# A change to a kernel

A Trainium2 kernel in raw Bass. Each change is traced through the code before it is run; then its result is given, and at the end why.

## The inputs

From the reference program:

~~~python
D_MODEL = 1024
BATCH = 1
SEQ = 256
DEPTH = 2
D_INNER = 2 * D_MODEL
D_MLSTM = D_INNER // 2
D_RET = D_INNER - D_MLSTM
N_HEADS_MLSTM = 4
N_HEADS_RET = 4
HD_M = D_MLSTM // N_HEADS_MLSTM
HD_R = D_RET // N_HEADS_RET
CONV_K = 4
CHUNK = 64
EPS = 1e-6
ROPE_BASE = 10000.0
D_IN_PROJ = 5 * D_MLSTM + 2 * N_HEADS_MLSTM + 4 * D_RET
N_PREV_CHUNKS = 8
BAND = (N_PREV_CHUNKS + 1) * CHUNK
BAND_PAD = N_PREV_CHUNKS * CHUNK
D_CONV = D_MODEL // 2
D_ATT = D_MODEL - D_CONV
D_MIX = D_CONV + D_ATT
HEAD_DIM = 64
N_HEADS = D_ATT // HEAD_DIM
CONV_WIDTH = 31
MAX_REL = 128
N_REL = 2 * MAX_REL + 1
D_IN_COLS = 2 * D_CONV + 3 * D_ATT
D_FF_DENSE = 2816
N_EXPERTS = 8
TOP_K = 2
D_FF_EXPERT = 3584
N_DENSE = (DEPTH + 1) // 2
N_MOE = DEPTH // 2
NEG_INF = -1e30
_drawn_inputs = setup_inputs
def setup_inputs(seed=0):
    out = dict(first_inputs(seed))
    for name, value in second_inputs(seed + 1).items():
        if name != "x":
            out[name + "_2"] = value
    return out
def setup_inputs(seed=0):
    import zlib
    import numpy as np
    out = dict(_drawn_inputs(seed))
    spreads = {}
    factors = {'norm_g': 3.784,
     'conv_b': 8.0,
     'b_igate': 64.0,
     'gn_m': 8.0,
     'gn_r': 5.732,
     'norm_mix_g_2': 5.961,
     'norm_ffn_g_2': 3.507,
     'conv_b_2': 6.891,
     'conv_ln_g_2': 5.942,
     'conv_ln_b_2': 6.975,
     'q_norm_g_2': 8.0,
     'k_norm_g_2': 6.651,
     'moe_b_router_2': 26.604}
    for name, (base, spread) in spreads.items():
        noise = np.random.default_rng([zlib.crc32(name.encode()), seed]).standard_normal(out[name].shape)
        drawn = base * np.exp(spread * noise) if base else spread * noise
        out[name] = __import__('jax').numpy.asarray(drawn.astype(out[name].dtype))
    for name, factor in factors.items():
        out[name] = (out[name] * factor).astype(out[name].dtype)
    return out
~~~

## The kernel

This version passes the check below. Parts that the changes do not touch are left out, as marked.

~~~python
import concourse.bass as bass
from concourse import mybir
from contextlib import ExitStack
import numpy as np
F32 = mybir.dt.float32
F32R = mybir.dt.float32r
I32 = mybir.dt.int32
ACT = mybir.ActivationFunctionType
ALU = mybir.AluOpType
AX = mybir.AxisListType
P = 128
S = 256
D = 1024
KD = D // P
L = 2
H = 4
HD = 256
D_INNER = 2048
D_MLSTM = 1024
D_RET = 1024
NPAIR = H // 2
CONV_K = 4
# ... lines 23 to 27 left out
CW = 31
# ... lines 29 to 33 left out
GROUP = 32
# ... lines 35 to 46 left out
C_HBC = C_HSUM + CT * NH2
# ... lines 48 to 51 left out
UW = 2048
RAW = 6
HALF = 3
# ... lines 55 to 59 left out
ADA_START, ADA_TURN, ADA_MIX, ADA_FF = 8, (9, 6), (6, 4), 24
MIX_ADA_FROM = (14, 20)
A_L0 = ADA_START
A_L1 = A_L0 + NPAIR * ADA_TURN[0]
A_MIX0 = A_L1 + NPAIR * ADA_TURN[1]
A_FF = A_MIX0 + ADA_MIX[0]
A_MIX1 = A_FF + ADA_FF
HEAD_UNITS = 9
# ... lines 68 to 79 left out
UNIT_L1 = H * HEAD_UNITS + OUT1_UNITS
UNIT_L2 = MIX_UNITS + OUT2_UNITS
S_B1 = 0
S_B2 = L * UNIT_L1
S_FF = S_B2 + UNIT_L2
S_B3 = S_FF + FF_UNITS + DOWN_UNITS
S_MOE = S_B3 + UNIT_L2
# ... lines 87 to 93 stand in the diff
SHIFT = {0: 0, 1: 72, 3: 24, 4: 48, 5: 96, 6: 120}
ROWS1_LOADED = 16 * 6 * L
ROWS_LOADED = 16 * (11 * L + 1)
BEFORE_QACC = 2 * D_INNER // P * S + 2 * S + 4 * (CONV_K - 1 + S)
# ... lines 98 to 101 left out
class Unit:
    def __init__(self, n, turn=0, per=0):
        self.n, self.turn, self.per = n, turn, per
    def count(self, k=1):
        return self.turn * self.per + (self.n + k) if self.per else self.n + k
    def free(self, k=1):
        return self.count(k + FREE0)
    def done(self, k=1):
        return self.count(k + DONE0)
    @property
    def raw(self):
        return self.n % HALF if self.n < S_MOE else MOE_SLOTS[(self.n - S_MOE) % RAW]
    @property
    def loads(self):
        slots = HALF if self.n < S_MOE else RAW
        if self.n < S_MOE:
            first = self.n // HALF
        else:
            first = (self.n - S_MOE) // RAW + ((S_MOE + HALF - 1 - self.raw) // HALF if self.raw < HALF else ADA_UNITS // HALF - sum(HALF + i % HALF == self.raw for i in ADA_SPARE))
        return self.turn * (16 * self.per // slots) + (16 * first + 16) if self.per else 16 * first + 16
    @property
    def hl(self):
        return self.n % HL
    @property
    def bank(self):
        return self.n % 2
    def plus(self, k):
        return Unit(self.n + k, self.turn, self.per)
class Ada:
    def __init__(self, n, first):
        self.n, self.col = n, 2 * (n - first)
# ... lines 133 to 139 stand in the diff
    @property
    def loads(self):
        return 16 * (self.n // HALF + 1 - sum(i < self.n and i % HALF == self.n % HALF for i in ADA_SPARE))
def ada_l0(pair):
    at = [(0, 0, pair * 2 + (8 + i)) for i in range(2)] + [(0, 1, pair * 6 + i) for i in range(6)] + [(1, 0, pair)]
    first = A_L0 + pair * ADA_TURN[0]
    return [(Ada(first + i, first),) + a for i, a in enumerate(at)]
# ... lines 147 to 153 left out
def ada_beside_ff(j):
    return j - j // 4 if j >= 0 and j % 4 != 3 and j - j // 4 < ADA_FF else None
# ... lines 156 to 162 stand in the diff
class Chain:
    def __init__(self, eng, sem):
        self.eng, self.sem, self.n, self.turn, self.per = eng, sem, 0, 0, 0
    def __call__(self, ins):
        self.mark(ins)
        self.wait()
    def mark(self, ins):
        ins.then_inc(self.sem, 1)
        self.n += 1
    def wait(self, back=0):
# ... lines 173 to 180 left out
def two_block_model(nc, x, positions, consts, c, w_ada, b_ada, norm_g, w_in, conv_w, conv_b, b_igate, b_fgate,
# ... lines 182 to 185 left out
    with ctx:
        def sb(name, shape, dt=F32, stack=ctx):
            return stack.enter_context(nc.sbuf_tensor(name, shape, dt))
        def sem(name):
            return ctx.enter_context(nc.semaphore(name))
        raw = sb("raw", [P, RAW, UW])
# ... lines 192 to 195 left out
        hhi = sb("hhi", [P, KD, S], F32R)
        hlo = sb("hlo", [P, KD, S], F32R)
        cst = sb("cst", [P, C_BEFORE])
        ones = sb("ones", [P, S])
# ... lines 200 to 202 left out
        par1 = sb("par1", [P, L, P])
        par2 = sb("par2", [P, L, P])
        taps2 = sb("taps2", [P, L, P])
        cact = sb("cact", [P, 2, KD])
# ... lines 207 to 213 stand in the diff
        b1 = ExitStack()
        yhi = sb("yhi", [P, D_INNER // P, S], F32R, b1)
# ... lines 216 to 223 left out
        osig = sb("osig", [P, 2, S], F32, b1)
        zsil = sb("zsil", [P, 2, S], F32, b1)
        bcs = sb("bcs", [P, 2, S], F32, b1)
# ... lines 227 to 239 left out
        g_i, g_f, g_tmp, g_lf, g_b, g_a, g_max, g_em = [x[0:H, i, j] for x in (rot,) for i in range(2) for j in range(2)] + \
# ... lines 241 to 247 left out
        sb("before_qk", [P, BEFORE_QACC + 8 * S], F32, bt)
# ... lines 249 to 251 left out
        posi = sb("posi", [P, S], I32, bt)
        bt.close()
        by = ExitStack()
        sb("before_ylo", [P, D_INNER // P * S], F32, by)
# ... lines 256 to 262 stand in the diff
        zpad = sb("zpad", [P, CT, CW - 1 + S], F32, b2)
        zacc = sb("zacc", [P, CT, S], F32, b2)
# ... lines 265 to 307 left out
        ps = [ctx.enter_context(nc.psum_tensor(f"ps{i}", [P, 512], F32)) for i in range(8)]
        ps2 = [b[:, :].rearrange("p (a s) -> p a s", a=2) for b in ps]
        ps4 = [b[:, :].rearrange("p (a s) -> p a s", a=4) for b in ps]
# ... lines 311 to 315 left out
        before, iota = bi[:, 0:P], bi[:, P:2 * P]
# ... lines 317 to 319 left out
        raw_in = [sem(f"raw_in{i}") for i in range(RAW)]
        c_in, rows1_in = sem("c_in"), sem("rows1_in")
        x_in, const_in, rows_in, gate_in, pos_in = sem("x_in"), sem("const_in"), sem("rows_in"), sem("gate_in"), sem("pos_in")
# ... lines 323 to 327 left out
        row_copied, mod_turned = sem("row_copied"), sem("mod_turned")
        relx_in, relx_ready, rep_out = sem("relx_in"), sem("relx_ready"), sem("rep_out")
        ident_in, spare_in = sem("ident_in"), [sem(f"spare_in{i}") for i in range(len(ADA_SPARE))]
        x_ready = sem("x_ready")
        rows_turned, c_turned, cact_ready = sem("rows_turned"), sem("c_turned"), sem("cact_ready")
        ada_free = sem("ada_free")
        ada_done = sem("ada_done")
        mod_taken = sem("mod_taken")
        cpad_ready, arow_ready, arow_turned = sem("cpad_ready"), sem("arow_ready"), sem("arow_turned")
        angle_ready, sin_ready = sem("angle_ready"), sem("sin_ready")
        squares, sum_ready, std_ready, t_ready, h_ready, hhi_ready, hlo_ready = (
# ... lines 339 to 344 stand in the diff
            sem("gates_done"), sem("gate_f"), sem("gate_ln"), sem("gate_em"), sem("gate_m"), sem("a_ready"),
            sem("a_turned"), sem("acol_ready"))
# ... lines 347 to 379 left out
        block = ctx.enter_context(nc.Block())
        @block.sync
        def _(sp):
# ... lines 383 to 386 left out
            def load(u, src, k):
                sp.wait_ge(raw_free, u.free(1 - (HALF if u.n < S_MOE else RAW)))
                sp.dma_start(raw[:, u.raw, :].rearrange("p (k n) -> p k n", k=k), src).then_inc(raw_in[u.raw], 16)
            def ada_load(a, block, l, at):
                if a.n >= ADA_START:
                    sp.wait_ge(ada_done, a.count(1 - HALF))
                elif a.n >= HALF:
                    sp.wait_ge(ada_done, a.n - HALF - len(ADA_SPARE) + 1)
                w = (w_ada, w_ada_2)[block][l].rearrange("(k p) n -> p k n", p=P)
                sp.dma_start(raw[:, a.raw, :].rearrange("p (k n) -> p k n", k=KD), w[:, :, bass.ds(at * 256, 256)])\
                    .then_inc(raw_in[a.raw], 16)
            for a in ADA_AT_START:
                if a[0].n in ADA_SPARE:
                    i = ADA_SPARE.index(a[0].n)
                    sp.dma_start(spares[i].rearrange("p (k n) -> p k n", k=KD),
                                 w_ada[0].rearrange("(k p) n -> p k n", p=P)[:, :, 256 * a[3]:256 * a[3] + 256]).then_inc(spare_in[i], 16)
# ... lines 403 to 406 left out
            for l in range(L):
                wl = w_in[l].rearrange("(k p) n -> p k n", p=P)
                u0 = Unit(S_B1 + l * UNIT_L1)
                for j in range(H * HEAD_UNITS):
# ... lines 411 to 416 left out
                    at = j % (2 * HEAD_UNITS)
# ... lines 418 to 454 left out
            sp.wait_ge(ada_done, ADA_UNITS)
# ... lines 456 to 470 left out
                    sp.dma_start(out[0, t * P:(t + 1) * P, 512 * half:512 * half + 512], otok[:, t, 512 * half:512 * half + 512])\
                        .then_inc(stored, 16)
# ... lines 473 to 483 stand in the diff
                    k = v.shape[0] // P
                    pool.dma_start(prow[at:at + k, 2 + l, :], v.rearrange("(k p) -> k p", p=P)).then_inc(rows_in, 16)
                for at, v in ((P2_QN, q_norm_g[l:l + 1, :]), (P2_KN, k_norm_g[l:l + 1, :])):
                    for half in range(2):
                        pool.dma_start(prow[at:at + 1, 2 + l, half * HD2:(half + 1) * HD2], v).then_inc(rows_in, 16)
                pool.dma_start(prow[0:CW * CT, 4 + l, :], conv_w_2[l, :, 0, :].rearrange("t (k p) -> (t k) p", p=P)).then_inc(rows_in, 16)
            pool.dma_start(prow[P2_FIN:P2_FIN + KD, 2, :], final_g.rearrange("(k p) -> k p", p=P)).then_inc(rows_in, 16)
            for l in range(L):
                pool.dma_start(relx[NH2 * l:NH2 * l + NH2, 127:EXT], rel_bias[l]).then_inc(relx_in, 16)
            pool.wait_ge(relx_in, 16 * L)
            nc.gpsimd.tensor_copy(relx[:, 0:127], relx[:, 127:128].broadcast_to([L * NH2, 127])).then_inc(relx_ready, 1)
# ... lines 495 to 497 left out
            for i in range(L * NH2):
                pool.wait_ge(unit_done, Unit(S_B1 + 2 * i + 4).done())
                l, n = i // NH2, i % NH2
                pool.dma_start(rep[l, n], ext[l, n:n + 1].broadcast_to([P, EXT])).then_inc(rep_out, 16)
            pool.wait_ge(rep_out, 16 * L * NH2)
# ... lines 503 to 517 left out
            def count(self, per, k):
                return self.n * per + k
# ... lines 520 to 528 left out
            def count(self, per, k):
                return self.turn * (self.jobs * per) + (self.n * per + k)
# ... lines 531 to 535 left out
            def count(self, k=1):
                return self.turn + ((0, 1, 1 + NE // 2, 0)[self.kind] + k)
# ... lines 538 to 542 left out
        def _(act):
            step = Chain(act, scalar_step)
            def high(u):
                act.wait_ge(raw_in[u.raw], u.loads)
                if u.n >= HL or u.per:
                    act.wait_ge(unit_done, u.done(1 - HL))
                nc.scalar.copy(whi[:, u.hl, :], raw[:, u.raw, :]).then_inc(hi_ready, 1)
            def inverse_root(to, of, ready, value, scale=1.0):
                n = to.shape[0]
                nc.scalar.preload_act_table_set(LOG_EXP)
# ... lines 553 to 562 stand in the diff
                    act.wait_ge(x_ready, 4 * norm_no(n) + i + 1)
                    nc.scalar.activation(h[:, 2 * i:2 * i + 2], xT[:, 2 * i:2 * i + 2], ACT.Square, scale=D ** -0.5)\
                        .then_inc(squares, 1)
                    if n == N_FINAL:
                        for k in range(2 * i, 2 * i + 2):
# ... lines 568 to 574 stand in the diff
                    nc.scalar.activation(rstd[:], rstd[:], ACT.Exp, scale=-0.5).then_inc(std_ready, 1)
                else:
                    inverse_root(rstd[:], ps2[7][:, 0], sum_ready, norm_no(n) + 1).then_inc(std_ready, 1)
            def norm_pair(n, i):
                for k in range(2 * i, 2 * i + 2):
                    act.wait_ge(t_ready, KD * norm_no(n) + k + 1)
                    shift = mod[:, SHIFT[n] + k:SHIFT[n] + k + 1]
                    if n in N_FULL:
# ... lines 583 to 591 stand in the diff
            def norm(n):
                if n:
                    norm_std(n)
                if n == N_FINAL:
                    norm_high(N_MIX[0])
                    act.wait_ge(sum_ready, norm_no(n) + 1)
                    step(nc.scalar.activation(acc[:, 1], ps2[7][:, 0], ACT.Ln, bias=eps[:]))
                    nc.scalar.activation(acc[:, 1], acc[:, 1], ACT.Exp, scale=-0.5).then_inc(gain_std_ready, 1)
                else:
                    norm_high(n)
            for l in range(L):
                for at, v in ((P1_BADA, b_ada[l]), (P1_NORM, norm_g[l]), (P1_CB, conv_b[l]), (P1_GNM, gn_m[l]), (P1_GNR, gn_r[l])):
                    k = v.shape[0] // P
                    act.dma_start(prow[at:at + k, l, :], v.rearrange("(k p) -> k p", p=P)).then_inc(rows1_in, 16)
                act.dma_start(prow[P1_CW:P1_CW + 64, l, :], conv_w[l].rearrange("t (k p) -> (t k) p", p=P)).then_inc(rows1_in, 16)
            act.wait_ge(c_turned, 1)
            nc.scalar.activation(cact[:], ps[6][:, 256:256 + 2 * KD].rearrange("p (a k) -> p a k", a=2), ACT.Silu)\
                .then_inc(cact_ready, 1)
# ... lines 610 to 629 left out
                inverse_root(den[:], hd.variance, var_done, hd.count(2, 2)).then_inc(sd_ready, 1)
# ... lines 631 to 646 stand in the diff
                    high(q.plus(LOOK))
# ... lines 648 to 650 left out
                    nc.scalar.copy(qpad[:, 0, :, CONV_K - 1:], ps2[q.bank]).then_inc(taken_s, 1)
                    if h_no:
                        retention_squares(hd.before)
                    high(k.plus(LOOK))
                    act.wait_ge(unit_done, k.done())
                    nc.scalar.copy(qpad[:, 1, :, CONV_K - 1:], ps2[k.bank]).then_inc(taken_s, 1)
# ... lines 657 to 661 left out
                    if h_no == 0:
                        nc.scalar.preload_act_table_set(LOG_EXP)
                        act.wait_ge(gate_f, l + 1)
                        step(nc.scalar.activation(g_tmp, g_f, ACT.Abs))
                        step(nc.scalar.activation(g_tmp, g_tmp, ACT.Exp, scale=-1.0))
                        nc.scalar.activation(g_tmp, g_tmp, ACT.Ln, bias=ones[0:H, 0:1]).then_inc(gate_ln, 1)
# ... lines 668 to 676 left out
                    nc.scalar.copy(bcs[:], ps2[3]).then_inc(bc_copied, 1)
                    act.wait_ge(unit_done, o.done())
                    nc.scalar.activation(osig[:], ps2[o.bank], ACT.Tanh, scale=0.5).then_inc(taken_s, 1)
# ... lines 680 to 684 left out
                    nc.scalar.activation(zsil[:], ps2[z.bank], ACT.Silu).then_inc(taken_s, 1)
# ... lines 686 to 696 left out
                    nc.scalar.copy(yhi[:, 2 * h_no:2 * h_no + 2, :], yf[0]).then_inc(yhi_ready, 1)
                    high(rz.plus(LOOK))
                    act.wait_ge(unit_done, rz.done())
                    nc.scalar.activation(zsil[:], ps2[rz.bank], ACT.Silu).then_inc(taken_s, 1)
# ... lines 701 to 705 left out
            def mixer(l, first):
# ... lines 707 to 713 left out
                def take_qk(i):
                    u, x, tiles = Unit(first + MIX_QK[i]), i % 2, slice(i - i % 2, i - i % 2 + 2)
                    act.wait_ge(unit_done, u.done())
                    nc.scalar.copy(q2[:, x, tiles], ps2[u.bank]).then_inc(qk_taken, 1)
                    act.wait_ge(qk_taken, 4 * l + i + 1)
                    nc.scalar.activation(sq2[:, x, tiles], q2[:, x, tiles], ACT.Square).then_inc(sq2_ready, 1)
                def take_values(half):
                    u = Unit(first + MIX_V[half])
                    act.wait_ge(unit_done, u.done())
                    nc.scalar.copy(v2[:, :, 256 * half:256 * half + 256], ps2[u.bank]).then_inc(v2_ready, 1)
                def head_roots(half):
                    nc.scalar.preload_act_table_set(LOG_EXP)
                    for i in range(2):
                        act.wait_ge(hss_done, 4 * l + 2 * half + i + 1)
                        to = rs2[:, i]
# ... lines 729 to 885 left out
            for half in range(2):
                act.wait_ge(out_turned, half + 1)
                nc.scalar.copy(otok[:, 0, 512 * half:512 * half + 512], ps[4 + half][:, :]).then_inc(first_ready, 1)
        @block.tensor
        def _(pe):
            mm = nc.tensor.matmul
            def products(u, norm=None):
                pe.wait_ge(raw_free, u.free())
                if norm is not None:
                    for k in range(KD):
                        pe.wait_ge(hlo_ready, KD * norm_no(norm) + k + 1)
# ... lines 897 to 945 left out
            def ada(a, bank):
                pe.wait_ge(ada_free, a.sums())
# ... lines 948 to 950 left out
                last.then_inc(ada_done, 1)
# ... lines 952 to 962 left out
            for i in range(L):
                last = nc.tensor.transpose(ps4[4][:, i], prow[:, i, :], ident)
            last.then_inc(rows_turned, 1)
            def ada_start(a):
                if a.n in ADA_SPARE:
                    i = ADA_SPARE.index(a.n)
                    pe.wait_ge(spare_in[i], 16)
                    w = spares[i]
# ... lines 971 to 999 stand in the diff
                ada_start(a[0])
# ... lines 1001 to 1020 left out
            def broadcast_gates(h_no):
                mm(ps[3][:, :], ones[0:H, 0:P], gdiag[:, h_no].rearrange("p b s -> p (b s)"), start=True, stop=True).then_inc(bc_done, 1)
# ... lines 1023 to 1031 left out
            for l in range(L):
                if l:
                    norm(l)
                for h_no in range(H):
# ... lines 1036 to 1039 left out
                    def ada_after(j):
                        at = h_no % 2 * HEAD_UNITS + j
# ... lines 1042 to 1053 left out
                    products(k)
                    ada_after(1)
# ... lines 1056 to 1066 stand in the diff
                    ada_after(2)
                    if h_no == 0:
                        pe.wait_ge(a_ready, l + 1)
                        for t in range(2):
                            last = mm(ps[5][:, t * H:(t + 1) * H], g_a[:, t * P:(t + 1) * P], ident[0:H, 0:H], start=True, stop=True)
# ... lines 1072 to 1091 left out
                    if hd.n == 0:
# ... lines 1093 to 1095 left out
                        last.then_inc(rows_turned, 1)
# ... lines 1097 to 1114 left out
                for j in range(OUT1_UNITS):
                    pe.wait_ge(ylo_ready, Head(l, j % H).count(2, j // H + 1))
# ... lines 1117 to 1120 left out
            def mixer(l, first):
# ... lines 1122 to 1157 left out
                def ada_rows(i):
                    a = ADA_AT_MIX[l][i][0]
                    pe.wait_ge(raw_in[a.raw], a.loads)
                    for k in range(KD):
                        g = GROUP * (k % 4)
                        last = mm(ps[7][g:g + GROUP, 0:S], cpad[:, k, GROUP - 1 - i:2 * GROUP - 1 - i],
                                  raw[:, a.raw, S * k:S * k + S], start=i == 0 and k < 4, stop=i == rows - 1 and k >= 4,
                                  skip_group_check=True)
# ... lines 1166 to 1263 left out
                    ada(ADA_AT_FF[ada_beside_ff(FF_UNITS + j - 1)][0], ps[7])
            mixer(1, S_B3)
# ... lines 1266 to 1272 stand in the diff
                for k in range(4 * (i % 2), 4 * (i % 2) + 4):
                    last = nc.tensor.transpose(ps[i][:, P * (k % 4):P * (k % 4) + P], h[:, k, i // 2 * P:(i // 2 + 1) * P], ident)
# ... lines 1275 to 1286 left out
            mm(ps[5][:, 2 * NE:3 * NE], ones[:, 0:P], chosen[1], start=False, stop=True).then_inc(rank_done, 1)
            def gather(g, half):
                to = ps4[(4, 7)[half]]
# ... lines 1290 to 1398 left out
        def _(dve):
            step = Chain(dve, vector_step)
            V = nc.vector
            def bc(ap, n):
                return ap.unsqueeze(1).broadcast_to([ap.shape[0], n, ap.shape[1]])
            def low(u):
# ... lines 1405 to 1407 left out
                V.tensor_tensor(wlo[:, u.hl, :], raw[:, u.raw, :], whi[:, u.hl, :].bitcast(F32), ALU.subtract).then_inc(raw_free, 1)
            def norm_tile(n, k):
# ... lines 1410 to 1428 stand in the diff
                        norm_low(n, k - back)
                for k in range(KD - back, KD):
                    norm_low(n, k)
            def residual(n, last_unit, gate):
                for p in range(4):
# ... lines 1434 to 1437 left out
                    for d in (2 * p, 2 * p + 1):
                        last = V.scalar_tensor_tensor(xT[:, d], ps2[2 + d // 2][:, d % 2], mod[:, gate + d:gate + d + 1],
                                                      xT[:, d], ALU.mult, ALU.add)
# ... lines 1441 to 1449 stand in the diff
                    if k < 2:
                        last = V.tensor_scalar(sums[k], w[:, k], cact[:, block, k:k + 1], None, ALU.mult)
                    else:
                        step.wait(back=1)
                        last = V.scalar_tensor_tensor(sums[k % 2], w[:, k], cact[:, block, k:k + 1], sums[k % 2], ALU.mult, ALU.add)
                    step.mark(last)
                step.wait()
                V.tensor_tensor(sums[0], sums[0], sums[1], ALU.add).then_inc(ada_free, 1)
            def take_mod(bank, col, n, block, l, at):
                par, base = (par1, P1_BADA) if block == 0 else (par2, P2_BADA)
                to = 3 * KD * (3 * l + block)
                return V.tensor_tensor(mod[:, bass.ds(at * 2 + to, 2 * n)], bank[:, col:col + 2 * n],
                                       par[:, l, bass.ds(at * 2 + base, 2 * n)], ALU.add)
            def amuls(norms):
                for n in norms:
                    l = (0, 1, None, 0, 0, 1, 1)[n]
                    g = par1[:, l, P1_NORM:P1_NORM + KD] if n < 2 else \
# ... lines 1467 to 1531 stand in the diff
            step(last)
            def column(l, h_no, base, tile):
                return par1[:, l, h_no * 2 + (base + tile):h_no * 2 + (base + tile) + 1]
# ... lines 1535 to 1542 stand in the diff
                step(V.tensor_tensor_scan(g_b, ones[0:H], g_lf, 0.0, ALU.mult, ALU.add))
                V.tensor_tensor(g_a, g_i, g_b, ALU.subtract).then_inc(a_ready, 1)
                dve.wait_ge(a_ready, l + 1)
                step(V.tensor_tensor_scan(g_max, ones[0:H], g_a, 0.0, ALU.mult, ALU.max))
                V.tensor_tensor(g_em, g_b, g_max, ALU.add).then_inc(gate_m, 1)
                for i in range(H):
                    V.tensor_scalar(gdiag[:, i, 0], g_max, cst[0:H, C_ID + i:C_ID + i + 1], -1.0, ALU.mult, ALU.mult)
# ... lines 1550 to 1553 left out
                V.tensor_copy(acol[:], ps[5][:, 0:2 * H].rearrange("p (t h) -> p t h", t=2)).then_inc(acol_ready, 1)
                dve.wait_ge(acol_ready, l + 1)
            def rotate(hd, u, x):
# ... lines 1557 to 1560 left out
                V.tensor_tensor(qacc[:, 1], ps2[u.bank], bc(sinT[:], 2), ALU.mult).then_inc(taken_v, 1)
# ... lines 1562 to 1564 left out
                last.then_inc(rot_done, 1) if x else step.mark(last)
# ... lines 1566 to 1572 left out
            def y_low(hd, kind, tile):
                dve.wait_ge(yhi_ready, hd.count(2, kind + 1))
                at = slice(hd.h * 2 + tile, hd.h * 2 + tile + 2)
                V.tensor_tensor(ylo[:, at, :], yf[kind], yhi[:, at, :].bitcast(F32), ALU.subtract).then_inc(ylo_ready, 1)
# ... lines 1577 to 1579 left out
            def take_pair(l, pair):
                ada_units = (ada_l0, ada_l1)[l](pair)
                dve.wait_ge(ada_done, ada_units[-1][0].count())
# ... lines 1583 to 1588 left out
            def angles():
                dve.wait_ge(pos_in, 16)
# ... lines 1591 to 1599 left out
            def take_rows():
                dve.wait_ge(rows_turned, 2)
                for l in range(L):
                    V.tensor_copy(par2[:, l, 0:P2_ROWS[l]], ps4[6][:, l, 0:P2_ROWS[l]])
                    last = V.tensor_scalar(taps2[:, l, 0:CW * CT], ps4[6][:, L + l, 0:CW * CT], 0.5, None, ALU.mult)
                last.then_inc(rows_taken, 1)
                dve.wait_ge(rows_taken, 1)
            for l in range(L):
# ... lines 1608 to 1613 stand in the diff
                    ada_units = (ada_l0, ada_l1)[l](h_no // 2)
                    def ada_after(j):
# ... lines 1616 to 1627 left out
                    for tap in range(CONV_K):
                        for x in range(2):
                            for t in range(2):
# ... lines 1631 to 1634 left out
                                else:
                                    step.wait(back=3)
# ... lines 1637 to 1685 left out
                for j in range(OUT1_UNITS - 1):
                    low(Unit(S_B1 + l * UNIT_L1 + H * HEAD_UNITS + j + LOOK))
                    if j == 0:
                        take_pair(l, 1)
                    if j == 2:
# ... lines 1691 to 1696 stand in the diff
                    V.tensor_scalar(amul[:, N_FINAL], par2[:, 0, P2_FIN:P2_FIN + KD], D ** -0.5, None, ALU.mult)
                    step(V.tensor_tensor(amul[:, N_MIX[0]], amul[:, N_MIX[0]], par2[:, 0, P2_FIN:P2_FIN + KD], ALU.mult))
                residual(l + 1, S_B1 + (l + 1) * UNIT_L1 - 1, 72 * l + 16)
            def mixer(l, first):
# ... lines 1701 to 1710 left out
                def conv(n):
                    for _ in range(min(n, len(taps))):
                        t, tap = taps.pop(0)
                        at = done + 3 * CW - len(taps)
                        to = sig[:, 1] if t == 2 and tap % 2 else zacc[:, t]
# ... lines 1716 to 1720 left out
                        else:
                            dve.wait_ge(conv_step, at - 2)
                            last = V.scalar_tensor_tensor(to, src, w, to, ALU.mult, ALU.add)
                        last.then_inc(conv_step, 1)
                        if not taps:
                            dve.wait_ge(conv_step, at)
# ... lines 1727 to 1732 left out
                def diagonals():
                    if l == 0:
# ... lines 1735 to 1739 left out
                        V.tensor_reduce(sel, ident.rearrange("p (g m) -> p m g", g=P // GROUP), axis=AX.X, op=ALU.add).then_inc(sel_ready, 1)
# ... lines 1741 to 1744 left out
                def biased(n):
                    b, of = n % 2, ps[2 + n % 2]
# ... lines 1747 to 1750 left out
                    step.wait(back=1)
# ... lines 1752 to 1767 left out
                V.tensor_copy(cpad[:, :, GROUP - 1:GROUP], cact[:, 1].unsqueeze(2)).then_inc(cpad_ready, 1)
# ... lines 1769 to 1845 left out
                rows, of = ADA_MIX[l], P2_BADA + 2 * MIX_ADA_FROM[l]
                to = 3 * KD * (3 * l + 1) + of - P2_BADA
# ... lines 1848 to 1933 left out
            def take_tokens(gather, half):
                at = slice(4 * half, 4 * half + 4)
# ... lines 1936 to 1974 left out
            def expert(job, following):
                chunks = JOB_UP // 4
                for i in range(JOB_UNITS):
# ... lines 1978 to 1983 left out
                    if i % 4 == 2 and 1 <= c <= chunks:
                        dve.wait_ge(thi_ready, job.count(chunks, c))
                        at = slice(4 * c - 4, 4 * c)
# ... lines 1987 to 2032 left out
def _shape_constants():
# ... lines 2034 to 2043 left out
    for j in range(CT):
        for half in range(2):
            c[HD2 * half:HD2 * half + HD2, C_HSUM + NH2 * j + 2 * j + half] = 1.0 / HD2
            at = C_HBC + P * j + HD2 * half
# ... lines 2048 to 2073 left out
~~~

## The check

Each version is built for the chip and then run in the instruction-level simulator with its race detector on. The run must end, and the outputs must be finite and agree with the reference within bounds. A version can fail by a data race, a semaphore race, a deadlock, NaN or inf, wrong values, a read of memory that it has not written, or a refusal by the build. The simulator fills memory that was never written with NaN and refuses most reads of bytes that still belong to an earlier tile.

## Change 1, to the kernel above

~~~diff
--- before.py
+++ after.py
@@ -87,7 +87,7 @@
 assert S_MOE % HALF == 2 and A_MIX1 + ADA_MIX[1] == ADA_UNITS and (2 * HEAD_UNITS) % HALF == 0 and JOB_UNITS % RAW == 0 and JOB_UNITS % HL == 0 and ADA_TURN[0] % HALF == 0 and ADA_TURN[1] % HALF == 0
 FREE0, DONE0 = HALF, 1
 N_FINAL, N_MIX, N_FFN = 2, (3, 5), (4, 6)
-N_FULL = (0, 1, 6)
+N_FULL = (6,)
 LOG_EXP = "natural_log_exp_and_others"
 def norm_no(n):
     return n if n <= N_FINAL else n - 1
@@ -133,7 +133,7 @@
     def count(self, k=1):
         return self.n + k
     def sums(self, k=1):
-        return self.count(k) if self.n < A_MIX0 else self.count(k - ADA_MIX[0])
+        return self.count(k - ADA_START) if self.n < A_MIX0 else self.count(k - ADA_START - ADA_MIX[0])
     @property
     def raw(self):
         return HALF + self.n % HALF
@@ -156,7 +156,6 @@
 ADA_AT_START = [(Ada(i, 0), 0, 0, i // 2 + ADA_START // 2 * (i % 2)) for i in range(ADA_START)]
 ADA_SPARE = (3, 4, 5)
 ADA_START_BANK = (5, 6, 2, 3)
-ADA_SPLIT = 4
 FIRST_UNIT_AT = 4
 ADA_AT_FF = [(Ada(A_FF + i, A_FF), 1) + ((0, 20 + i) if i < 4 else (1, i - 4)) for i in range(ADA_FF)]
 ADA_AT_MIX = [[(Ada(first + i, first), 1, l, MIX_ADA_FROM[l] + i) for i in range(ADA_MIX[l])] for l, first in enumerate((A_MIX0, A_MIX1))]
@@ -207,7 +206,7 @@
         mod = sb("mod", [P, ADA_UNITS * 2])
         amul = sb("amul", [P, 7, KD])
         wgate = sb("wgate", [P, L, KD, 2 * H])
-        gbias = sb("gbias", [H, L, 2])
+        gbias = sb("gbias", [GROUP + H, L])
         rstd = sb("rstd", [P, S])
         acc = sb("acc", [P, HALF, S])
         acc2 = sb("acc2", [P, S])
@@ -256,7 +255,13 @@
         spare = sb("spare", [P, 2, UW], F32, by)
         by.close()
         spares = [spare[:, 0], spare[:, 1], gsq[:].rearrange("p k s -> p (k s)")]
-        mrow = [x[0:1].rearrange("p j s -> p (j s)") for x in (osig, zsil)]
+        mrow = [x.rearrange("p j s -> p (j s)") for x in (osig, zsil)]
+        cfirst = bcs[:, 0].rearrange("p (k m) -> p k m", k=KD)
+        gw = ExitStack()
+        sb("before_arg", [P, BEFORE_QACC + 20 * S], F32, gw)
+        ghi = sb("ghi", [P, KD, GROUP + H], F32R, gw)
+        glo = sb("glo", [P, KD, GROUP + H], F32R, gw)
+        gw.close()
         b2 = ExitStack()
         y2hi = sb("y2hi", [P, KD, S], F32R, b2)
         y2lo = sb("y2lo", [P, KD, S], F32R, b2)
@@ -339,6 +344,7 @@
             sem("squares"), sem("sum_ready"), sem("std_ready"), sem("t_ready"), sem("h_ready"), sem("hhi_ready"),
             sem("hlo_ready"))
         rows_done = sem("rows_done")
+        cfirst_ready, ghi_ready, glo_ready = sem("cfirst_ready"), sem("ghi_ready"), sem("glo_ready")
         gain_squares, gain_sum_ready, moment_ready, gain_std_ready = (
             sem("gain_squares"), sem("gain_sum_ready"), sem("moment_ready"), sem("gain_std_ready"))
         gates_done, gate_f, gate_ln, gate_em, gate_m, a_ready, a_turned, acol_ready = (
@@ -473,11 +479,13 @@
             sp.wait_ge(stored, 64)
         @block.gpsimd
         def _(pool):
-            pool.dma_start(posi[:], positions[0:1, :].broadcast_to([P, S])).then_inc(pos_in, 16)
+            pool.wait_ge(ada_done, ADA_START - 2)
             for l in range(L):
                 pool.dma_start(wgate[:, l], w_in[l].rearrange("(k p) n -> p k n", p=P)[:, :, GATE_COL:RET_COL]).then_inc(gate_in, 16)
-                pool.dma_start(gbias[:, l, 0:1], b_igate[l].rearrange("(h o) -> h o", o=1)).then_inc(gate_in, 16)
-                pool.dma_start(gbias[:, l, 1:2], b_fgate[l].rearrange("(h o) -> h o", o=1)).then_inc(gate_in, 16)
+                for at, v in ((0, b_igate), (GROUP, b_fgate)):
+                    pool.dma_start(gbias[at:at + H, l:l + 1], v[l].rearrange("(h o) -> h o", o=1)).then_inc(gate_in, 16)
+                if l == 0:
+                    pool.dma_start(posi[:], positions[0:1, :].broadcast_to([P, S])).then_inc(pos_in, 16)
             for l in range(L):
                 for at, v in ((P2_BADA, b_ada_2[l]), (P2_MIX, norm_mix_g[l]), (P2_FFN, norm_ffn_g[l]), (P2_CB, conv_b_2[l]),
                               (P2_LG, conv_ln_g[l]), (P2_LB, conv_ln_b[l])):
@@ -553,10 +561,9 @@
                 act.wait_ge(ready, value)
                 step(nc.scalar.activation(to, of, ACT.Ln, bias=eps[0:n], scale=scale))
                 return nc.scalar.activation(to, to, ACT.Exp, scale=-0.5)
-            def take_row(p):
-                act.wait_ge(ada_done, min(2 * p + 2, ADA_START - 1))
-                w = 512 if p < 3 else 256
-                nc.scalar.copy(mrow[p % 2][:, 0:w], ps[ADA_START_BANK[p]][0:1, 0:w]).then_inc(row_copied, 1)
+            def take_rows(p):
+                act.wait_ge(ada_done, 2 * p + 2)
+                nc.scalar.copy(mrow[p % 2], ps[ADA_START_BANK[p]][:, :]).then_inc(row_copied, 1)
             def norm_std(n):
                 nc.scalar.preload_act_table_set(LOG_EXP)
                 for i in range(4):
@@ -568,7 +575,7 @@
                             last = nc.scalar.activation(gsq[:, k], xT[:, k], ACT.Square, scale=amul[:, N_FINAL, k:k + 1])
                         last.then_inc(gain_squares, 1)
                 if n == 0:
-                    take_row(0)
+                    take_rows(0)
                 if n == N_FINAL:
                     act.wait_ge(moment_ready, 1)
                     step(nc.scalar.activation(rstd[:], acc[:, 0], ACT.Ln))
@@ -583,9 +590,6 @@
                         nc.scalar.activation(h[:, k], h[:, k], ACT.Identity, bias=shift).then_inc(h_ready, 1)
                     else:
                         nc.scalar.activation(hhi[:, k], h[:, k], ACT.Identity, bias=shift).then_inc(hhi_ready, 1)
-                if n in N_FULL[:2]:
-                    act.wait_ge(h_ready, KD * N_FULL.index(n) + 2 * i + 2)
-                    nc.scalar.copy(hhi[:, 2 * i:2 * i + 2], h[:, 2 * i:2 * i + 2]).then_inc(hhi_ready, 2)
             def norm_high(n):
                 for i in range(KD // 2):
                     norm_pair(n, i)
@@ -631,16 +635,22 @@
             def retention_high(hd):
                 act.wait_ge(y_ready, hd.count(2, 2))
                 nc.scalar.copy(yhi[:, KD + 2 * hd.h:KD + 2 * hd.h + 2, :], yf[1]).then_inc(yhi_ready, 1)
-            high(Unit(S_B1))
+            def gates_high(l):
+                act.wait_ge(gate_in, 16 * 3 * L)
+                for i in range(2):
+                    nc.scalar.copy(ghi[:, :, GROUP * i:GROUP * i + H], wgate[:, l, :, H * i:H * i + H]).then_inc(ghi_ready, 1)
             for l in range(L):
                 if l:
                     norm(l)
                 else:
                     for p in range(4):
                         if p:
-                            take_row(p)
+                            take_rows(p)
                         norm_pair(0, p)
+                        if p == 1:
+                            high(Unit(S_B1))
                     high(Unit(S_B1 + 1))
+                gates_high(l)
                 for h_no in range(H):
                     hd = Head(l, h_no)
                     q, k, v, o, z, rq, rk, rv, rz = hd.units
@@ -971,29 +981,18 @@
                 else:
                     pe.wait_ge(raw_in[a.raw], a.loads)
                     w = raw[:, a.raw]
-                if a.n < ADA_START - 1:
-                    o = ps[ADA_START_BANK[a.n // 2]][0:1, 256 * (a.n % 2):256 * (a.n % 2) + 256]
-                    for k in range(ADA_SPLIT, KD):
-                        mm(o, cact[:, 0, k:k + 1], w[:, 256 * k:256 * k + 256], start=k == ADA_SPLIT, stop=False)
-                    pe.wait_ge(ada_free, a.sums())
-                    last = mm(o, ones[:, 0:1], acc[:, a.n % HALF], start=False, stop=True)
-                    last.then_inc(ada_done, 1)
-                    return
-                for j in range(2):
-                    o = ps[7][:, j:j + 1]
-                    for k in range(ADA_SPLIT, KD):
-                        mm(o, w[:, 256 * k + P * j:256 * k + P * j + P], cact[:, 0, k:k + 1], start=k == ADA_SPLIT, stop=False)
-                    if j == 0:
-                        pe.wait_ge(ada_free, a.sums())
-                    last = mm(o, acc[:, a.n % HALF, j * P:(j + 1) * P], ones[:, 0:1], start=False, stop=True)
+                for k in range(KD):
+                    g = GROUP * (k % 4)
+                    last = mm(ps[ADA_START_BANK[a.n // 2]][g:g + GROUP, S * (a.n % 2):S * (a.n % 2) + S], cfirst[:, k],
+                              w[:, S * k:S * k + S], start=k < 4, stop=k >= 4, skip_group_check=True)
                 last.then_inc(ada_done, 1)
             def turn_rows(p):
                 pe.wait_ge(row_copied, p + 1)
-                for i in range(4 if p < 3 else 2):
-                    last = mm(ps[ADA_START_BANK[p]][:, i:i + 1], mrow[p % 2][:, P * i:P * i + P], ones[0:1, 0:1], start=True, stop=True)
+                for i in range(4):
+                    last = mm(ps[ADA_START_BANK[p]][:, i:i + 1], mrow[p % 2][:, P * i:P * i + P], ones[:, 0:1], start=True, stop=True)
                 last.then_inc(mod_turned, 1)
             pe.wait_ge(memset_done, 1)
-            pe.wait_ge(cact_ready, 1)
+            pe.wait_ge(cfirst_ready, 1)
             pe.wait_ge(x_ready, 4)
             for a in ADA_AT_START:
                 n = a[0].n
@@ -1056,11 +1055,12 @@
                     if h_no:
                         retention_variance(hd.before)
                     else:
-                        pe.wait_ge(gate_in, 16 * 3 * L)
-                        pe.wait_ge(h_ready, KD * (l + 1))
-                        for g in range(2):
-                            for d in range(KD):
-                                last = mm(ps2[6][0:H, g], wgate[:, l, d, g * H:(g + 1) * H], h[:, d], start=d == 0, stop=d == KD - 1)
+                        pe.wait_ge(glo_ready, 2 * l + 2)
+                        sums = ps2[6][0:GROUP + H, 0]
+                        for d in range(KD):
+                            mm(sums, ghi[:, d], hhi[:, d], start=d == 0, stop=False)
+                            mm(sums, ghi[:, d], hlo[:, d], start=False, stop=False)
+                            last = mm(sums, glo[:, d], hhi[:, d], start=False, stop=d == KD - 1)
                         last.then_inc(gates_done, 1)
                     pe.wait_ge(taken_s, hd.count(7, 1))
                     token_products(v)
@@ -1266,7 +1266,7 @@
             norm(N_FFN[1])
             pe.wait_ge(router_in, 48)
             for k in range(KD):
-                pe.wait_ge(h_ready, KD * 2 + k + 1)
+                pe.wait_ge(h_ready, k + 1)
                 last = mm(ps[7][0:NE, 0:S], wr[:, k], h[:, k], start=k == 0, stop=k == KD - 1)
             last.then_inc(logits_done, 1)
             for i in range(4):
@@ -1410,19 +1410,15 @@
                 V.scalar_tensor_tensor(h[:, k], xT[:, k], amul[:, n, k:k + 1], rstd[:], ALU.mult, ALU.mult).then_inc(t_ready, 1)
             def norm_low(n, k):
                 dve.wait_ge(hhi_ready, KD * norm_no(n) + k + 1)
-                if n in N_FULL:
-                    last = V.tensor_tensor(hlo[:, k], h[:, k], hhi[:, k].bitcast(F32), ALU.subtract)
-                else:
-                    last = V.scalar_tensor_tensor(hlo[:, k], h[:, k], mod[:, SHIFT[n] + k:SHIFT[n] + k + 1],
-                                                  hhi[:, k].bitcast(F32), ALU.add, ALU.subtract)
-                last.then_inc(hlo_ready, 1)
+                V.scalar_tensor_tensor(hlo[:, k], h[:, k], mod[:, SHIFT[n] + k:SHIFT[n] + k + 1],
+                                       hhi[:, k].bitcast(F32), ALU.add, ALU.subtract).then_inc(hlo_ready, 1)
             def norm(n):
                 dve.wait_ge(std_ready, norm_no(n) + 1)
                 if n == N_FFN[1]:
                     for k in range(KD):
                         norm_tile(n, k)
                     return
-                back = 3 if n in N_FULL else 1
+                back = 1
                 for k in range(KD):
                     norm_tile(n, k)
                     if k >= back:
@@ -1441,9 +1437,8 @@
                     last.then_inc(x_ready, 1)
             def ada(a, block, l, at):
                 dve.wait_ge(raw_in[a.raw], a.loads)
-                dve.wait_ge(ada_free, a.sums(0)) if a.n else None
-                if a.n >= HALF:
-                    dve.wait_ge(ada_done, a.count(1 - HALF))
+                dve.wait_ge(ada_free, a.sums(0)) if a.n > ADA_START else None
+                dve.wait_ge(ada_done, a.count(1 - HALF))
                 w = raw[:, a.raw, :].rearrange("p (k n) -> p k n", k=KD)
                 sums = (acc[:, a.n % HALF], acc2[:])
                 for k in range(KD):
@@ -1467,65 +1462,45 @@
                         par2[:, l, P2_MIX:P2_MIX + KD] if n in N_MIX else par2[:, l, P2_FFN:P2_FFN + KD]
                     last = V.scalar_tensor_tensor(amul[:, n], mod[:, SHIFT[n] + KD:SHIFT[n] + 2 * KD], 1.0, g, ALU.add, ALU.mult)
                 step(last)
-            V.memset(ones[:], 1.0)
+            step(V.memset(ones[:], 1.0))
             V.memset(mean256[:], 1.0 / HD).then_inc(raw_free, FREE0)
             V.memset(eps[:], EPS).then_inc(memset_done, 1)
+            def gates_clear():
+                for x in (ghi, glo):
+                    V.tensor_scalar(x[:], bc(ones[:, 0:GROUP + H], KD), 0.0, None, ALU.mult)
+            gates_clear()
+            step(V.memset(cfirst, 0.0))
+            dve.wait_ge(cact_ready, 1)
+            V.tensor_copy(cfirst[:, :, 0:1], cact[:, 0].unsqueeze(2)).then_inc(cfirst_ready, 1)
             dve.wait_ge(x_turned, 1)
             for b in range(4):
                 V.tensor_copy(xT[:, 2 * b:2 * b + 2], ps2[b]).then_inc(x_ready, 1)
-            dve.wait_ge(cact_ready, 1)
-            def ada_start(a, block, l, at):
-                dve.wait_ge(ada_free, a.sums(0)) if a.n else None
-                if a.n in ADA_SPARE:
-                    i = ADA_SPARE.index(a.n)
-                    dve.wait_ge(spare_in[i], 16)
-                    w = spares[i]
-                else:
-                    dve.wait_ge(raw_in[a.raw], a.loads)
-                    w = raw[:, a.raw]
-                if a.n >= HALF:
-                    dve.wait_ge(ada_done, a.count(1 - HALF))
-                to = acc[:, a.n % HALF]
-                step(V.tensor_scalar(to, w[:, 0:256], cact[:, block, 0:1], None, ALU.mult))
-                for k in range(1, ADA_SPLIT):
-                    last = V.scalar_tensor_tensor(to, w[:, 256 * k:256 * k + 256], cact[:, block, k:k + 1], to, ALU.mult, ALU.add)
-                    if k < ADA_SPLIT - 1:
-                        step(last)
-                last.then_inc(ada_free, 1)
             def modulate(p):
                 dve.wait_ge(mod_turned, p + 1)
                 to, of = (x.rearrange("p (a j) -> p a j", a=2)[:, :, 2 * p:2 * p + 2]
                           for x in (mod[:, 0:2 * KD], par1[:, 0, P1_BADA:P1_BADA + 2 * KD]))
                 sums = ps[ADA_START_BANK[p]][:, 0:4].rearrange("p (a j) -> p a j", a=2)
-                if p < 3:
-                    step(V.tensor_tensor(to, sums, of, ALU.add))
-                else:
-                    step.mark(V.tensor_tensor(to[:, 0], sums[:, 0], of[:, 0], ALU.add))
-                    dve.wait_ge(ada_done, ADA_START)
-                    step(V.tensor_tensor(to[:, 1], ps[7][:, 0:2], of[:, 1], ALU.add))
+                step(V.tensor_tensor(to, sums, of, ALU.add))
                 step(V.scalar_tensor_tensor(amul[:, 0, 2 * p:2 * p + 2], mod[:, KD + 2 * p:KD + 2 * p + 2], 1.0,
                                             par1[:, 0, P1_NORM + 2 * p:P1_NORM + 2 * p + 2], ALU.add, ALU.mult))
                 for k in (2 * p, 2 * p + 1):
                     norm_tile(0, k)
-            for a in ADA_AT_START:
-                ada_start(*a)
-                n = a[0].n
-                if n == 1:
-                    dve.wait_ge(rows_turned, 1)
-                    step(V.tensor_copy(par1[:], ps4[4][:, 0:2]))
-                if n == 2:
-                    dve.wait_ge(std_ready, 1)
-                if n >= 2 and n % 2 == 0:
-                    modulate(n // 2 - 1)
-                    for k in range(n - 4, n - 2):
-                        if k >= 0:
-                            norm_low(0, k)
-                if n == FIRST_UNIT_AT + 1:
+            def gates_low(l):
+                for i in range(2):
+                    dve.wait_ge(ghi_ready, 2 * l + i + 1)
+                    V.tensor_tensor(glo[:, :, GROUP * i:GROUP * i + H], wgate[:, l, :, H * i:H * i + H],
+                                    ghi[:, :, GROUP * i:GROUP * i + H].bitcast(F32), ALU.subtract).then_inc(glo_ready, 1)
+            dve.wait_ge(rows_turned, 1)
+            step(V.tensor_copy(par1[:], ps4[4][:, 0:2]))
+            dve.wait_ge(std_ready, 1)
+            for p in range(4):
+                modulate(p)
+                for k in ((), (0, 1, 2, 3), (4, 5), (6, 7))[p]:
+                    norm_low(0, k)
+                if p == 1:
                     low(Unit(S_B1))
-            modulate(3)
-            for k in range(4, KD):
-                norm_low(0, k)
             low(Unit(S_B1 + 1))
+            gates_low(0)
             V.memset(qpad[:, :, :, 0:CONV_K - 1], 0.0)
             for l in range(L):
                 last = V.tensor_scalar(par1[:, l, P1_GNM:P1_GNM + KD], par1[:, l, P1_GNM:P1_GNM + KD], 0.5, None, ALU.mult)
@@ -1535,8 +1510,8 @@
             def gates(l):
                 dve.wait_ge(gates_done, l + 1)
                 dve.wait_ge(gate_in, 16 * 3 * L)
-                V.tensor_scalar(g_f, ps2[6][0:H, 1], gbias[:, l, 1:2], None, ALU.add).then_inc(gate_f, 1)
-                V.tensor_scalar(g_i, ps2[6][0:H, 0], gbias[:, l, 0:1], None, ALU.add)
+                V.tensor_scalar(g_f, ps2[6][GROUP:GROUP + H, 0], gbias[GROUP:GROUP + H, l:l + 1], None, ALU.add).then_inc(gate_f, 1)
+                V.tensor_scalar(g_i, ps2[6][0:H, 0], gbias[0:H, l:l + 1], None, ALU.add)
                 dve.wait_ge(gate_f, l + 1)
                 dve.wait_ge(gate_ln, l + 1)
                 step(V.scalar_tensor_tensor(g_lf, g_f, 0.0, g_tmp, ALU.min, ALU.subtract))
@@ -1608,6 +1583,7 @@
                 if l:
                     norm(l)
                     low(Unit(S_B1 + l * UNIT_L1 + 1))
+                    gates_low(l)
                 for h_no in range(H):
                     hd = Head(l, h_no)
                     q, k, v, o, z, rq, rk, rv, rz = hd.units
@@ -1691,6 +1667,7 @@
                         retention_finish(Head(l, H - 1))
                 dve.wait_ge(mod_taken, (2, 4)[l])
                 if l == 0:
+                    gates_clear()
                     amuls((1,))
                 else:
                     amuls((N_MIX[0],))
~~~

### Trace

Step 1, hunks in order.
- N_FULL becomes (6,); `sums` subtracts ADA_START; ADA_SPLIT goes.
- gbias becomes [36, 2]; mrow takes all partitions of osig and zsil.
- cfirst is a view of bcs[:, 0] as [P, 8, 32]; ghi and glo [P, 8, 36] F32R sit at offset BEFORE_QACC + 20*S.
- New semaphores: cfirst_ready, ghi_ready, glo_ready.
- Pool waits `ada_done` 6 first; the gate loads and posi are reordered.
- ACT: `take_rows` copies whole banks; the hhi copy from h goes; `high(Unit(S_B1))` moves; `gates_high` is added.
- PE: the start units run on 32-row groups in banks 5, 6, 2, 3; `turn_rows` contracts 128 partitions; gates come from ghi/glo with hhi/hlo into ps2[6]; the router's `h_ready` count drops.
- DVE: the start sums go; clears, cfirst, `gates_low` and the modulate loop come; the gate bias for g_f is read at partition 32.

Step 2, ada_free. The old start units gave 8 increments, now none. Unit 8 on PE waits `a.sums()` = 8 + (1 - 8) = 1, which is the first increment from DVE's `ada`. On DVE, unit 8 skips the wait (`a.n > ADA_START` is false), and unit 9 waits 9 - 8 = 1. Past A_MIX0 the six mixer units are subtracted too, as before. The `ada_done` wait for unit 8 is 8 + 1 - 3 = 6, which eight start increments meet. Counts agree.

Step 3, raw and spare slots. Units 0, 1, 2 use slots 3, 4, 5; units 3, 4, 5 use the spares; units 6 and 7 return to slots 3 and 4 after `ada_done` 1 and 2. PE alone now reads the weights, and `last.then_inc(ada_done, 1)` follows that read. Unit 8 loads slot 5 after `ada_done` 6; its count is 16*(2+1-1) = 32, the second load there. Overwriting is closed.

Step 4, start matmuls. For k = 0..7, g = 0, 32, 64, 96 twice; `start=k < 4` opens each quadrant and k + 4 adds. Output is [32, 256] from a [128, 32] stationary operand. Unit 1 starts in the bank holding unit 0's finished columns: the Trainium skill says first_mm clears the written-bits of bank and quadrant, not data, so columns 0:256 survive. All 128 partitions by 512 columns get written, so the full-bank `take_rows` reads nothing unwritten. Rows other than 0 of each group are zeros, because cfirst is zeroed and only `cfirst[:, :, 0:1]` is filled. Contracting 128 partitions with ones adds the four partials. Even units are shift and odd units scale, so turned columns 0,1 and 2,3 match modulate's `(a j)`. Values hold.

Step 5, are those banks free? Bank 6 held the turned c: ACT reads it before `cact_ready`, DVE waits on that before `cfirst_ready`, and PE waits on that. Banks 2 and 3 held x; `pe.wait_ge(x_ready, 4)` covers them. Bank p is copied after `ada_done` 2p+2, and PE overwrites columns 0:4 after `row_copied` p+1. Ordered.

Step 6, is there a cycle over the four pairs? ACT takes rows 0 inside `norm_std(0)` after `ada_done` 2; DVE waits `std_ready`, then `mod_turned` 1; norm_tile raises `t_ready` to 2; ACT does pair 0, then rows 1 after `ada_done` 4. At p = 1 DVE runs norm_low 0..3 needing `hhi_ready` 4, which ACT's pair 1 supplies, then `low(Unit(S_B1))` after ACT's `high`. At p = 3 ACT needs `ada_done` 8 where the old version needed 7. Were PE to issue `turn_rows(3)` before unit 7, this would hang. Those calls stand in lines 1001 to 1020, left out; nothing printed puts that call there. mrow[0] is reused at p = 2 only after `t_ready` 4 and so after `turn_rows(0)`. No cycle in the printed lines.

Step 7, h_ready. Only norm 6 is in N_FULL, so only it increments; the router waits k + 1. The gates no longer use h, and `norm_low` adds the shift, as hlo = t + shift - hhi. The hhi increments stay one per tile, so `KD * norm_no(n) + k + 1` holds.

Step 8, ghi and glo. Clearing reads `ones`, after `step(V.memset(ones[:], 1.0))`. Outputs are F32R written by compute instructions, [128, 8, 36] both sides. ACT's writes of columns 0:4 and 32:36 come after `t_ready` waits, hence behind the clear on the in-order DVE queue. The subtraction waits `ghi_ready` 2l + i + 1, and PE waits `glo_ready` 2l + 2, which also covers ghi. Stationary width is 36, output ps2[6][0:36, 0], one accumulation from d = 0 to d = 7. Products hi·hi, hi·lo and lo·hi keep accuracy near fp32.

Step 9, aliasing. Offset 9740 + 5120 = 14860 floats, length 576. Could it meet cfirst, osig, posi, or staging not yet consumed at the early clear? Lines 216 to 223, 227 to 239, 241 to 247 and 249 to 251 are left out, so the owner cannot be named. For layer 1 the bytes are cleared again after `retention_finish(Head(l, H - 1))` and `mod_taken`, before `residual`, while `gates_high(1)` follows norm 1, which waits on x_ready. An overlap with cfirst's leftovers would touch only the padding columns, whose sums land in PSUM rows nobody reads. Open, but no conflict is printed.

Step 10, gate biases. gbias[0:4] and [32:36] are loaded, three DMAs per layer, total 96 = 16*3*L, which every consumer waits for in full. The g_f instruction has PSUM input at 32, pointer scalar at 32 and output at 0. The Trainium skill's hang condition for VectorE needs two SBUF tensor inputs in different quadrants; here there is only one tensor input, in PSUM. Rows 4..31 of gbias are never read. Legal.

Step 11, pool's delay. The start needs c, x, ident and rows1; rows1 is issued by ACT. Pool's printed loads (posi, gates, rows, relx) serve later work, and `ada_done` 6 waits for none of them. posi previously loaded while mrow was used and was read afterwards, so it lies outside osig and zsil. Its landing beside cfirst, still read by units 6 and 7, depends on the left-out layout; no overlap is visible.

Step 12, weighing. No printed line yields a fault. The riskiest new access is ghi/glo in aliased memory; reuse in layer 1 is closed by the second `gates_clear()` and `pe.wait_ge(glo_ready, 2 * l + 2)`. The residual risks are an unseen overlap (a race) and, behind it, an unseen `turn_rows` position (a hang). The forecast is a pass.

Verdict before the run: it passes the check (chance of passing: 75 in 100).

### Result

The version passed the check. It also gave the right result on a Trainium2 chip.

## Why change 1 passed

A near version read memory that it had not written, or went out of bounds:

~~~text
RuntimeError: Attempt to read data for sbuf tensor ghi (id: 59) accessed memory that's potentially conflicting with
  - arg (line 187, 
~~~

From that version to this one:

~~~diff
--- before.py
+++ after.py
@@ -1466,6 +1466,8 @@
             V.memset(mean256[:], 1.0 / HD).then_inc(raw_free, FREE0)
             V.memset(eps[:], EPS).then_inc(memset_done, 1)
-            for x in (ghi, glo):
-                V.tensor_scalar(x[:], bc(ones[:, 0:GROUP + H], KD), 0.0, None, ALU.mult)
+            def gates_clear():
+                for x in (ghi, glo):
+                    V.tensor_scalar(x[:], bc(ones[:, 0:GROUP + H], KD), 0.0, None, ALU.mult)
+            gates_clear()
             step(V.memset(cfirst, 0.0))
             dve.wait_ge(cact_ready, 1)
@@ -1666,4 +1668,5 @@
                 dve.wait_ge(mod_taken, (2, 4)[l])
                 if l == 0:
+                    gates_clear()
                     amuls((1,))
                 else:
~~~

The change was most easily broken at the reuse of `ghi` in layer 1. Its place is set after a pad named `before_arg`, so it shares bytes with `arg`, as the message confirms. The first clear fills all 36 columns of each of the 8 slices, but `gates_high(l)` writes only columns 0:4 and 32:36, while PE reads the whole `ghi[:, d]`. Once `arg` has been written over those bytes (likely in layer 0 after its gates; the lines that write `arg` are left out), columns 4:32 would still belong to `arg` in layer 1.

The near version cleared once, at the start, and the simulator refused the read of `ghi` as conflicting with `arg`. This version puts `gates_clear()` under `if l == 0:` after the `mod_taken` wait. It stands before `residual(l + 1, ...)` on the same DVE queue; ACT reaches `gates_high(1)` only after norm 1, which waits on `x_ready` from that residual. PE then waits `glo_ready` 4.

The deciding rule is the check's: most reads of bytes still belonging to an earlier tile are refused, this one among them. In values, columns 4:32 feed only PSUM rows 4:32, which `gates` does not read. The near version on a chip is not run.

The trace in hindsight. The forecast was right. Step 12 decided it by naming the second `gates_clear()` as the closing line. Step 9 is false where it says "the owner cannot be named": the printed pad is called `before_arg`, and the message names `arg`. That step weighed the padding only by value, which is true of rows 4:32 but not of the ownership rule. Steps 6, 9 and 11 rested partly on left-out lines. The pass settles step 6's doubt over `turn_rows(3)` and, for the simulator, the overlap doubts of steps 9 and 11; the chip gave the right result as well. The other recounted numbers agree: offset 14860, `loads` 32, `gate_in` 96.

To carry over. When a padded operand in aliased memory is reused in a later round, compare the columns rewritten each round with the columns the matmul reads. If another tensor takes those bytes in between, the padding must be written again.
